# A change to a kernel

A Trainium2 kernel in raw Bass. Each change is traced through the code before it is run; then its result is given, and at the end why.

## The inputs

From the reference program:

~~~python
D_MODEL = 1024
BATCH = 1
SEQ = 1024
DEPTH = 1
GMLP_WIDTH = D_MODEL
GMLP_GROUPS = 8
GMLP_GROUP_DIM = GMLP_WIDTH // GMLP_GROUPS
GMLP_CHUNK = 128
HGRN_HEADS = 8
HGRN_DK = 128
HGRN_DV = D_MODEL // HGRN_HEADS
HGRN_KEY_WIDTH = HGRN_HEADS * HGRN_DK
HGRN_VAL_WIDTH = HGRN_HEADS * HGRN_DV
HGRN_CHUNK = 64
HGRN_SCALE = HGRN_DK ** -0.5
N_BRANCHES = 2
D_FF = -(-(8 * D_MODEL) // (3 * 256)) * 256
IN_SIZES = (GMLP_WIDTH, GMLP_WIDTH, HGRN_KEY_WIDTH, HGRN_KEY_WIDTH,
            HGRN_VAL_WIDTH, HGRN_VAL_WIDTH, D_MODEL, D_MODEL)
IN_WIDTH = sum(IN_SIZES)
NORM_EPS = 1e-6
kernel_name = "gmlp_hgrn2_gated_hybrid_block"
_drawn_inputs = setup_inputs
def setup_inputs(seed: int = 0) -> dict:
    key = jax.random.key(seed)
    ks = jax.random.split(key, 16)
    f32 = jnp.float32
    def normal(k, shape, scale):
        return jax.random.normal(k, shape, f32) * scale
    return {
        "x": normal(ks[0], (BATCH, SEQ, D_MODEL), 1.0),
        "norm_mix_g": 1.0 + normal(ks[1], (DEPTH, D_MODEL), 0.05),
        "w_in": normal(ks[2], (DEPTH, D_MODEL, IN_WIDTH), D_MODEL ** -0.5),
        "gmlp_ln_g": 1.0 + normal(ks[3], (DEPTH, GMLP_WIDTH), 0.05),
        "gmlp_ln_b": normal(ks[4], (DEPTH, GMLP_WIDTH), 0.02),
        "gmlp_w_s": normal(ks[5], (DEPTH, GMLP_GROUPS, GMLP_CHUNK, GMLP_CHUNK), GMLP_CHUNK ** -0.5),
        "gmlp_b_s": 1.0 + normal(ks[6], (DEPTH, GMLP_GROUPS, GMLP_CHUNK), 0.1),
        "hgrn_lb_table": normal(ks[7], (DEPTH + 1, HGRN_KEY_WIDTH), 0.5),
        "hgrn_norm_g": 1.0 + normal(ks[8], (DEPTH, HGRN_DV * HGRN_HEADS), 0.05),
        "w_branch_a": normal(ks[9], (DEPTH, GMLP_WIDTH, D_MODEL), GMLP_WIDTH ** -0.5),
        "w_branch_b": normal(ks[10], (DEPTH, HGRN_VAL_WIDTH, D_MODEL), HGRN_VAL_WIDTH ** -0.5),
        "w_out": normal(ks[11], (DEPTH, D_MODEL, D_MODEL), D_MODEL ** -0.5),
        "norm_ffn_g": 1.0 + normal(ks[12], (DEPTH, D_MODEL), 0.05),
        "w_gate_up": normal(ks[13], (DEPTH, D_MODEL, 2 * D_FF), D_MODEL ** -0.5),
        "w_down": normal(ks[14], (DEPTH, D_FF, D_MODEL), D_FF ** -0.5),
        "norm_final_g": 1.0 + normal(ks[15], (D_MODEL,), 0.05),
    }
def setup_inputs(seed=0):
    import zlib
    import numpy as np
    out = dict(_drawn_inputs(seed))
    spreads = {}
    factors = {'gmlp_ln_g': 4.974,
     'gmlp_ln_b': 24.535,
     'hgrn_norm_g': 3.755,
     'gmlp_b_s': 2.959,
     'norm_ffn_g': 2.784}
    for name, (base, spread) in spreads.items():
        noise = np.random.default_rng([zlib.crc32(name.encode()), seed]).standard_normal(out[name].shape)
        drawn = base * np.exp(spread * noise) if base else spread * noise
        out[name] = __import__('jax').numpy.asarray(drawn.astype(out[name].dtype))
    for name, factor in factors.items():
        out[name] = (out[name] * factor).astype(out[name].dtype)
    return out
~~~

## The kernel

This version passes the check below. Parts that the changes do not touch are left out, as marked.

~~~python
from contextlib import ExitStack
import concourse.bass as bass
from concourse import mybir
F32 = mybir.dt.float32
F32R = mybir.dt.float32r
I32 = mybir.dt.int32
ACT = mybir.ActivationFunctionType
ALU = mybir.AluOpType
P = 128
T = 1024
H = T // 2
D = 1024
KC = D // P
HEADS = 8
CH = 64
NCH = T // CH
NSC = T // P
D_FF = -(-(8 * D) // (3 * 256)) * 256
FC = D_FF // P
EPS = 1e-6
DK_SCALE = float(P) ** -0.5
PARTS = [8, 7, 7]
assert sum(PARTS) == FC
N_HEAD = 0
N_GATE_B = N_HEAD + 4 * HEADS
N_OUT_B = N_GATE_B + KC
N_V = N_OUT_B + KC
N_U = N_V + KC
N_GATE_A = N_U + KC
N_MERGE = N_GATE_A + 2 * KC
N_PART = []
# ... lines 32 to 35 left out
N_BLOCKS = _n
POOL_SQUARES = 3
V_MIX, V_LB0, V_LB1, V_HG, V_LNG, V_LNB, V_FFN, V_FIN = range(8)
def build(nc, x_t, w_stream, vectors, w_spatial, b_spatial, out_t):
    with ExitStack() as ctx:
        def sb(name, shape, dt=F32, stack=ctx):
            return stack.enter_context(nc.sbuf_tensor(name, shape, dt))
        def sem(name):
            return ctx.enter_context(nc.semaphore(name))
# ... lines 45 to 54 left out
        inv_rms = sb("inv_rms", [P, T])
# ... lines 56 to 66 left out
        def alias(name, shape, dt=F32):
            with nc.sbuf_tensor(name, shape, dt) as t:
                return t
# ... lines 70 to 78 left out
            def hb(name, shape=(P, T)):
                return sb(name, list(shape), F32, heads)
# ... lines 81 to 102 left out
        proj = [ctx.enter_context(nc.psum_tensor(f"proj{i}", [P, T], F32)) for i in range(2)]
        ps_a = ctx.enter_context(nc.psum_tensor("ps_a", [P, T], F32))
        ps_b = ctx.enter_context(nc.psum_tensor("ps_b", [P, T], F32))
        w_loaded = [sem(f"w_loaded{i}") for i in range(2)]
        w_hi_ready, w_lo_ready = sem("w_hi_ready"), sem("w_lo_ready")
        proj_done = sem("proj_done")
# ... lines 109 to 128 left out
        qry_ready, dec_ready, dec2_ready = sem("qry_ready"), sem("dec_ready"), sem("dec2_ready")
        exp_mid, exp_out = sem("exp_mid"), sem("exp_out")
        k_mid_ready, q_mid_ready = sem("k_mid_ready"), sem("q_mid_ready")
        k_end_ready, q_cum_ready = sem("k_end_ready"), sem("q_cum_ready")
        k_out_ready, q_sc_ready = sem("k_out_ready"), sem("q_sc_ready")
        i_feat_ready, i_tok_ready, k_tok_ready = sem("i_feat_ready"), sem("i_tok_ready"), sem("k_tok_ready")
        i_turned, k_turned = sem("i_turned"), sem("k_turned")
# ... lines 136 to 160 left out
        def f32(ap):
            return ap.bitcast(F32)
        def chunks(t2d):
            return t2d.rearrange("p (c t) -> p c t", t=CH)
        def later(k):
            return not isinstance(k, int) or k > 0
        def stepped(engine, count, body):
            body(0)
            with engine.Fori(1, count) as k:
                body(k)
        halves = [slice(0, H), slice(H, T)]
        def supers(t2d):
            return t2d.rearrange("p (c t) -> p c t", t=P)
        tail_tokens = [slice(0, H), slice(H, H + H // 2), slice(H + H // 2, T)]
        last_parts = PARTS[-1]
        n_tail = N_PART[-1] + 2 * last_parts
        def tail_weight(c):
            if c < 2:
                return w_hi[c][:, 0:last_parts, :], w_lo[c][:, 0:last_parts, :]
            return tuple(t[:, c - 2, 0:last_parts * P].rearrange("p (k n) -> p k n", n=P) for t in (ffn_hi, h_lo))
        def tail_bank(q, s):
            return proj[q // 2 % 2][:, q % 2 * H:q % 2 * H + (s.stop - s.start)]
        act_before = [sum(PARTS[:i]) for i in range(len(PARTS))]
        @block.sync
# ... lines 185 to 200 left out
        def _(pool):
# ... lines 202 to 220 left out
            nc.gpsimd.affine_select(out=spatial_t[:], in_=spatial_t[:], compare_op=ALU.is_ge, fill=0.0, base=0,
                                    pattern=[[0, KC], [1, P]], channel_multiplier=-1).then_inc(const_ready, 1)
            pool.wait_ge(proj_done, 2 * N_V)
            pool.dma_start(b_bcast[:].rearrange("p g t -> p (g t)"),
                           b_spatial.broadcast_to([P, KC * P])).then_inc(bsp_loaded, 16)
            pool.wait_ge(proj_done, 2 * N_MERGE)
            for c in range(KC):
                pool.dma_start(resid[:, c, :], x_t[:, c, :]).then_inc(x_again[c], 16)
        @block.scalar
        def _(act):
            def split_hi(n, i):
                act.wait_ge(w_loaded[i], 8 * (n - i) + 16)
                if not isinstance(n, int) or n >= 2:
                    act.wait_ge(proj_done, 2 * n - 2)
                nc.scalar.copy(w_hi[i][:], w_raw[i][:]).then_inc(w_hi_ready, 1)
            def rms_guess(s, count):
                act.wait_ge(ve_ready, count)
                nc.scalar.activation(inv_rms[:, s], work[0][:, s], ACT.Abs_reciprocal_sqrt).then_inc(r0_ready, 1)
            act.wait_ge(const_ready, 1)
            nc.scalar.copy(ones_r[:], ones[:]).then_inc(ones_rounded, 1)
            act.wait_ge(vec_loaded, 16)
            for c in range(KC):
                act.wait_ge(x_loaded[c], 16)
                nc.scalar.activation(h_hi[:, c, :], x_in[:, c, :], ACT.Copy,
                                     scale=vecs[:, V_MIX, c:c + 1]).then_inc(h_hi_ready, 1)
                if c == 0:
                    split_hi(0, 0)
                if c == 2:
                    act.wait_ge(lb_step, 3)
                    nc.scalar.activation(lb_tmp[:, 1:3, :], lb_tmp[:, 1:3, :], ACT.Exp).then_inc(lb_exp, 1)
                if c == 3:
                    split_hi(1, 1)
                for q in range(POOL_SQUARES, KC):
                    if c == min(q + 1, KC - 1):
                        nc.scalar.activation(squares[:, q, :], x_in[:, q, :], ACT.Square).then_inc(sq_ready, 1)
            split_hi(2, 0)
            rms_guess(slice(0, T), 1)
            def gate_b(c):
                act.wait_ge(gb_scaled, c + 1)
                nc.scalar.activation(merged[:, c, :], merged[:, c, :], ACT.Sigmoid).then_inc(gate_b_ready, 1)
            def head(h, own=True):
                n = 4 * h
                small = later(h)
                if later(h):
                    split_hi(n + 1, 1)
                if small:
                    split_hi(n + 2, 0)
                if own:
                    act.wait_ge(f_scaled, h + 1)
                    nc.scalar.activation(fgt[:], fgt[:], ACT.Sigmoid).then_inc(sig_ready, 1)
                    act.wait_ge(key_ready, h + 1)
                    nc.scalar.activation(fgt[:], fgt[:], ACT.Ln).then_inc(logf_ready, 1)
                else:
                    gate_b(0)
                if own:
                    act.wait_ge(last_ready, h + 1)
                    if small:
                        act.wait_ge(q_sc_ready, 2 * h)
                    nc.scalar.activation(dec[:], chunks(cum[:])[:, :, CH - 1], ACT.Exp).then_inc(dec_ready, 1)
                    if small:
                        act.wait_ge(diag_done, h)
                    nc.scalar.activation(k_mid[:], fgt[:], ACT.Exp, scale=-1.0).then_inc(exp_mid, 1)
                    nc.scalar.activation(q_mid[:], fgt[:], ACT.Exp).then_inc(exp_mid, 1)
                else:
                    gate_b(1)
                split_hi(n + 3, 1)
                if own:
                    if small:
                        act.wait_ge(cross_done, h)
                        act.wait_ge(k_out_ready, 2 * h)
                    nc.scalar.activation(k_end[:], to_last[:], ACT.Exp).then_inc(exp_out, 1)
                    nc.scalar.activation(q_cum[:], cum[:], ACT.Exp).then_inc(exp_out, 1)
                else:
                    gate_b(2)
                if small:
                    act.wait_ge(o_done, h)
                    if not isinstance(h, int) or h >= 2:
                        act.wait_ge(o_ready, h - 1)
                    nc.scalar.activation(o_sq[:], ps_b[:], ACT.Square).then_inc(osq_ready, 1)
                    act.wait_ge(osq_ready, h)
                    nc.scalar.copy(o_sq_hi[:], o_sq[:]).then_inc(osq_hi_ready, 1)
                split_hi(n + 4, 0)
                if small:
                    act.wait_ge(ove_ready, h)
                    nc.scalar.activation(k_tok[:], o_sq[:], ACT.Abs_reciprocal_sqrt).then_inc(or0_ready, 1)
                if own:
                    act.wait_ge(g_scaled, h + 1)
                    nc.scalar.activation(s_gate[:], s_gate[:], ACT.Silu).then_inc(gate_ready, 1)
                else:
                    gate_b(3)
# ... lines 311 to 314 left out
            act.wait_ge(q_sc_ready, 2 * HEADS)
            head(HEADS, own=False)
            act.wait_ge(o_ready, HEADS)
            for k in range(4):
                split_hi(N_GATE_B + 5 + k, 1 - k % 2)
                for j in range(2):
                    nc.scalar.copy(o_hi[:, 2 * k + j, :], o_raw[:, 2 * k + j, :]).then_inc(o_hi_ready, 1)
                gate_b(4 + k)
            with act.Fori(0, KC // 2) as k:
                for i in range(2):
                    split_hi(2 * k + (N_OUT_B + 1 + i), 1 - i)
            def v_pair(k):
                for i in range(2):
                    split_hi(2 * k + (N_V + 1 + i), 1 - i)
                    act.wait_ge(v_scaled, 2 * k + (i + 1))
                    nc.scalar.activation(work[i][:], work[i][:], ACT.Gelu_apprx_tanh).then_inc(vg_ready, 1)
            stepped(act, KC // 2, v_pair)
            def copy_a(g):
                act.wait_ge(a_raw_ready, g + 1)
                nc.scalar.copy(a_hi[:, g, :], work[1][:]).then_inc(a_hi_ready, 1)
            def u_pair(k):
                for i in range(2):
                    g = 2 * k + i
                    split_hi(g + (N_U + 1), 1 - i)
                    if i or later(k):
                        copy_a(g - 1)
                    else:
                        act.wait_ge(stat_step, 1)
                        nc.scalar.activation(ln_r[:], ln_ve[:], ACT.Abs_reciprocal_sqrt).then_inc(ln_r0_ready, 1)
                    act.wait_ge(u_scaled, g + 1)
                    nc.scalar.activation(work[0][:], work[0][:], ACT.Gelu_apprx_tanh).then_inc(ug_ready, 1)
            stepped(act, KC // 2, u_pair)
            def a_step(j):
                split_hi(2 * j + (N_GATE_A + 1), 1)
                if not later(j):
                    copy_a(KC - 1)
                act.wait_ge(ga_scaled, j + 1)
                nc.scalar.activation(work[2][:], work[2][:], ACT.Sigmoid).then_inc(gate_a_ready, 1)
                split_hi(2 * j + (N_GATE_A + 2), 0)
            stepped(act, KC, a_step)
            for c in range(KC):
                act.wait_ge(m_ready, c + 1)
                nc.scalar.copy(h_hi[:, c, :], merged[:, c, :]).then_inc(m_hi_ready, 1)
            for c in range(KC):
                split_hi(c + (N_MERGE + 1), 1 - c % 2)
                act.wait_ge(x1_ready, c + 1)
                nc.scalar.activation(ffn_hi[:, c, :], resid[:, c, :], ACT.Copy,
                                     scale=vecs[:, V_FFN, c:c + 1]).then_inc(ffn_hi_ready, 1)
                if c:
                    act.wait_ge(ssq_step, c)
                nc.scalar.activation(work[1][:], resid[:, c, :], ACT.Square).then_inc(x1_sq, 1)
            for p, parts in enumerate(PARTS):
                def ff_step(j):
                    n = N_PART[p] + 2 * j
                    k = act_before[p] + j
                    split_hi(n + 1, 1)
                    if p == 0 and not later(j):
                        rms_guess(slice(0, T), 2)
                    act.wait_ge(ff_scaled, k + 1)
                    nc.scalar.activation(work[0][:], work[0][:], ACT.Silu).then_inc(silu_ready, 1)
                    split_hi(n + 2, 0)
                    act.wait_ge(act_raw, k + 1)
                    nc.scalar.copy(act_hi[:, j, :], work[1][:]).then_inc(act_hi_ready, 1)
                stepped(act, parts, ff_step)
                n_down = N_PART[p] + 2 * parts
                if p < len(PARTS) - 1:
                    with act.Fori(0, KC // 2) as k:
                        for i in range(2):
                            split_hi(2 * k + (n_down + 1 + i), 1 - i)
            split_hi(n_tail + 1, 1)
            def tail_hi(c):
                act.wait_ge(w_loaded[c % 2], 8 * (n_tail + c - c % 2) + 16)
                nc.scalar.copy(tail_weight(c)[0], w_raw[c % 2][:, 0:last_parts, :]).then_inc(w_hi_ready, 1)
            for c in range(2, 6):
                tail_hi(c)
            act.wait_ge(act_lo_ready, FC)
            for part, s in enumerate(tail_tokens):
                for c in range(KC):
                    q = KC * part + c
                    act.wait_ge(down_ready, KC * (len(PARTS) - 1) + q + 1)
                    if c:
                        act.wait_ge(ssq_step, KC + (KC - 1) * part + c)
                    nc.scalar.activation(work[1][:, s], resid[:, c, s], ACT.Square).then_inc(x1_sq, 1)
                    if q < 2:
                        tail_hi(6 + q)
                    if part and c == 1:
                        rms_guess(tail_tokens[part - 1], 2 + part)
            rms_guess(tail_tokens[-1], 2 + len(tail_tokens))
        @block.vector
        def _(dve):
            def split_lo(n, i):
                dve.wait_ge(w_hi_ready, n + 1)
                if not isinstance(n, int) or n >= 2:
                    dve.wait_ge(proj_done, 2 * n - 2)
                nc.vector.tensor_tensor(w_lo[i][:], w_raw[i][:], f32(w_hi[i][:]), ALU.subtract
                                        ).then_inc(w_lo_ready, 1)
            def inverse_rms(s, count, between=None):
                dve.wait_ge(ssq_done, count)
                nc.vector.tensor_scalar(work[0][:, s], ps_a[:, s], 1.0 / D, EPS, ALU.mult, ALU.add
                                        ).then_inc(ve_ready, 1)
                if between is not None:
                    between()
                dve.wait_ge(r0_ready, count)
                nc.vector.tensor_tensor(work[2][:, s], inv_rms[:, s], inv_rms[:, s], ALU.mult).then_inc(newton, 1)
                dve.wait_ge(newton, 2 * count - 1)
                nc.vector.scalar_tensor_tensor(out=work[2][:, s], in0=work[0][:, s], scalar=-0.5, in1=work[2][:, s],
                                               op0=ALU.mult, op1=ALU.mult).then_inc(newton, 1)
                dve.wait_ge(newton, 2 * count)
                nc.vector.scalar_tensor_tensor(out=inv_rms[:, s], in0=work[2][:, s], scalar=1.5, in1=inv_rms[:, s],
                                               op0=ALU.add, op1=ALU.mult).then_inc(rms_ready, 1)
                dve.wait_ge(rms_ready, count)
            def times_inv_rms(out, i, scaled):
                scale_tile(out, proj[i], scaled)
            def scale_tile(out, ps, scaled):
                nc.vector.tensor_tensor(out, ps[:], inv_rms[:], ALU.mult).then_inc(scaled, 1)
            nc.vector.memset(keep[:], 1.0).then_inc(lb_step, 1)
            nc.vector.memset(scores[:], 0.0).then_inc(lb_step, 1)
# ... lines 432 to 438 left out
            def add_squares(c):
                dve.wait_ge(sq_ready, c - POOL_SQUARES + 1)
                if c > POOL_SQUARES + 1:
                    dve.wait_ge(ssq_first, c - POOL_SQUARES - 1)
                nc.vector.tensor_tensor(squares[:, POOL_SQUARES, :], squares[:, POOL_SQUARES, :],
                                        squares[:, c, :], ALU.add).then_inc(ssq_first, 1)
            for c in range(KC):
                dve.wait_ge(h_hi_ready, c + 1)
                nc.vector.scalar_tensor_tensor(out=h_lo[:, c, :], in0=x_in[:, c, :], scalar=vecs[:, V_MIX, c:c + 1],
                                               in1=f32(h_hi[:, c, :]), op0=ALU.mult, op1=ALU.subtract
                                               ).then_inc(h_lo_ready, 1)
                if c == 0:
                    split_lo(0, 0)
                if c == 3:
                    split_lo(1, 1)
                if c - 1 > POOL_SQUARES + 1:
                    add_squares(c - 2)
            add_squares(KC - 2)
            add_squares(KC - 1)
            dve.wait_ge(sq_pool, 2 * POOL_SQUARES - 1)
            dve.wait_ge(ssq_first, KC - POOL_SQUARES - 1)
            nc.vector.tensor_tensor(squares[:, 0, :], squares[:, 0, :], squares[:, POOL_SQUARES, :], ALU.add
                                    ).then_inc(ssq_first, 1)
            dve.wait_ge(lb_exp, 2)
            nc.vector.tensor_tensor(lb_tmp[:, 3, :], lb_tmp[:, 1, :], lb_tmp[:, 2, :], ALU.add).then_inc(lb_step, 1)
            dve.wait_ge(lb_step, 4)
            nc.vector.reciprocal(lb_tmp[:, 3, :], lb_tmp[:, 3, :]).then_inc(lb_step, 1)
            dve.wait_ge(lb_step, 5)
            nc.vector.tensor_tensor(lb[:], lb_tmp[:, 1, :], lb_tmp[:, 3, :], ALU.mult).then_inc(lb_step, 1)
            dve.wait_ge(lb_step, 6)
            nc.vector.tensor_scalar(one_minus_lb[:], lb[:], -1.0, 1.0, ALU.mult, ALU.add).then_inc(lb_step, 1)
            dve.wait_ge(lb_step, 7)
            inverse_rms(slice(0, T), 1, between=lambda: split_lo(2, 0))
            def head(h, own=True):
                n = 4 * h
                small = later(h)
                if small:
                    split_lo(n + 1, 1)
                if small:
                    dve.wait_ge(i_turned, h)
                    if not isinstance(h, int) or h >= 2:
                        dve.wait_ge(o_ready, h - 1)
                    nc.vector.tensor_copy(i_tok[:], ps_a[:]).then_inc(i_tok_ready, 1)
                dve.wait_ge(proj_done, 2 * n + 2)
                if own:
                    if small:
                        dve.wait_ge(exp_mid, 2 * h)
                    times_inv_rms(fgt[:], 0, f_scaled)
                else:
                    times_inv_rms(merged[:, 0, :], 0, gb_scaled)
                if small:
                    split_lo(n + 2, 0)
                    dve.wait_ge(k_turned, h)
                    nc.vector.tensor_copy(k_tok[:, 0:T - P], ps_b[:, 0:T - P]).then_inc(k_tok_ready, 1)
                if own:
                    dve.wait_ge(sig_ready, h + 1)
                    nc.vector.tensor_scalar(fgt[:], fgt[:], one_minus_lb[:, bass.ds(h, 1)], lb[:, bass.ds(h, 1)], ALU.mult, ALU.add
                                            ).then_inc(f_ready, 1)
                    dve.wait_ge(f_ready, h + 1)
                    nc.vector.tensor_scalar(key[:], fgt[:], -1.0, 1.0, ALU.mult, ALU.add).then_inc(key_ready, 1)
                if own:
                    dve.wait_ge(logf_ready, h + 1)
                    if small:
                        dve.wait_ge(exp_out, 2 * h)
                    nc.vector.tensor_tensor_scan(cum[:], keep[:], fgt[:], 0.0, ALU.mult, ALU.add
                                                 ).then_inc(cum_ready, 1)
                    dve.wait_ge(cum_ready, h + 1)
                    nc.vector.tensor_tensor(chunks(fgt[:]), chunks(cum[:]),
                                            chunks(cum[:])[:, :, CH // 2 - 1:CH // 2].broadcast_to([P, NCH, CH]),
                                            ALU.subtract).then_inc(mid_ready, 1)
                    nc.vector.tensor_tensor(chunks(to_last[:]),
                                            chunks(cum[:])[:, :, CH - 1:CH].broadcast_to([P, NCH, CH]),
                                            chunks(cum[:]), ALU.subtract).then_inc(last_ready, 1)
                if small:
                    dve.wait_ge(ds_done, h)
                    if not isinstance(h, int) or h >= 2:
                        dve.wait_ge(o_done, h - 1)
                    ds = supers(ps_a[:])
                    nc.vector.tensor_copy(state[:, 0, :], ds[:, 0, :]).then_inc(state_step, 1)
                    for c in range(1, NSC - 1):
                        dve.wait_ge(state_step, (NSC - 1) * (h - 1) + c)
                        nc.vector.scalar_tensor_tensor(out=state[:, c, :], in0=state[:, c - 1, :],
                                                       scalar=dec2[:, c:c + 1], in1=ds[:, c, :],
                                                       op0=ALU.mult, op1=ALU.add).then_inc(state_step, 1)
                dve.wait_ge(proj_done, 2 * n + 4)
                if own:
                    if small:
                        dve.wait_ge(q_cum_ready, h)
                    nc.vector.scalar_tensor_tensor(out=qry[:], in0=proj[1][:], scalar=DK_SCALE, in1=inv_rms[:],
                                                   op0=ALU.mult, op1=ALU.mult).then_inc(qry_ready, 1)
                else:
                    times_inv_rms(merged[:, 1, :], 1, gb_scaled)
                if small:
                    dve.wait_ge(const_ready, 3)
                    dve.wait_ge(diag_done, h)
                    nc.vector.copy_predicated(scores[:], causal[:].bitcast(I32)[:, None, :].broadcast_to([P, NSC, P]),
                                              supers(ps_b[:])).then_inc(diag_ready, 1)
                split_lo(n + 3, 1)
                if own:
                    dve.wait_ge(exp_mid, 2 * h + 1)
                    nc.vector.tensor_tensor(k_mid[:], k_mid[:], key[:], ALU.mult).then_inc(k_mid_ready, 1)
                    dve.wait_ge(exp_mid, 2 * h + 2)
                    dve.wait_ge(qry_ready, h + 1)
                    nc.vector.tensor_tensor(q_mid[:], q_mid[:], qry[:], ALU.mult).then_inc(q_mid_ready, 1)
                if small:
                    dve.wait_ge(cross_done, h)
                    dve.wait_ge(diag_ready, h)
                    nc.vector.tensor_copy(scores[0:CH, :, CH:P],
                                          ps_a[0:CH, 0:H].rearrange("p (c t) -> p c t", t=CH)
                                          ).then_inc(cross_ready, 1)
                dve.wait_ge(proj_done, 2 * n + 6)
                if own:
                    if small:
                        dve.wait_ge(i_turned, h)
                    scale_tile(i_feat[:], proj[0] if small else ps_b, i_feat_ready)
                else:
                    times_inv_rms(merged[:, 2, :], 0, gb_scaled)
                if small:
                    dve.wait_ge(osq_hi_ready, h)
                    nc.vector.tensor_tensor(o_sq_lo[:], o_sq[:], f32(o_sq_hi[:]), ALU.subtract
                                            ).then_inc(osq_lo_ready, 1)
                split_lo(n + 4, 0)
                if own:
                    dve.wait_ge(exp_out, 2 * h + 1)
                    nc.vector.tensor_tensor(k_end[:], k_end[:], key[:], ALU.mult).then_inc(k_end_ready, 1)
                    dve.wait_ge(exp_out, 2 * h + 2)
                    nc.vector.tensor_tensor(q_cum[:], q_cum[:], qry[:], ALU.mult).then_inc(q_cum_ready, 1)
                    dve.wait_ge(dec_ready, h + 1)
                    d = dec[:].rearrange("p (c two) -> p c two", two=2)
# ... lines 568 to 577 left out
                    if small:
                        dve.wait_ge(o_done, h)
                    dve.wait_ge(q_cum_ready, h + 1)
                    nc.vector.tensor_tensor(qs[:, :, 1, :], qc[:, :, 1, :],
                                            d[:, :, 0:1].broadcast_to([P, NSC, CH]), ALU.mult).then_inc(q_sc_ready, 1)
                    nc.vector.tensor_tensor(dec2[:], d[:, :, 0], d[:, :, 1], ALU.mult).then_inc(dec2_ready, 1)
                    nc.vector.tensor_copy(qs[:, :, 0, :], qc[:, :, 0, :]).then_inc(q_sc_ready, 1)
                if small:
# ... lines 586 to 601 left out
                    nc.vector.tensor_tensor(o_raw[:, h - 1, :], o_raw[:, h - 1, :], k_tok[:], ALU.mult
                                            ).then_inc(o_ready, 1)
                dve.wait_ge(proj_done, 2 * n + 8)
                if own:
                    times_inv_rms(s_gate[:], 1, g_scaled)
                else:
# ... lines 608 to 610 left out
            with dve.Fori(2, HEADS) as h:
                head(h)
            head(HEADS, own=False)
            with dve.Fori(0, 2) as k:
                for i in range(2):
                    split_lo(2 * k + (N_GATE_B + 5 + i), 1 - i)
                    for j in range(2):
                        c = 4 * k + (2 * i + j)
                        dve.wait_ge(o_hi_ready, c + 1)
                        nc.vector.tensor_tensor(o_lo[:, c, :], o_raw[:, c, :], f32(o_hi[:, c, :]), ALU.subtract
                                                ).then_inc(o_lo_ready, 1)
                    dve.wait_ge(proj_done, 4 * k + (2 * (N_GATE_B + 4 + i) + 2))
                    times_inv_rms(merged[:, 2 * k + (4 + i), :], i, gb_scaled)
            with dve.Fori(0, KC // 2) as k:
                for i in range(2):
                    split_lo(2 * k + (N_OUT_B + 1 + i), 1 - i)
                    dve.wait_ge(proj_done, 4 * k + (2 * (N_OUT_B + i) + 2))
                    dve.wait_ge(gate_b_ready, 2 * k + (i + 1))
                    nc.vector.tensor_tensor(merged[:, 2 * k + i, :], proj[i][:], merged[:, 2 * k + i, :], ALU.mult
                                            ).then_inc(part_ready, 1)
            v_rows = v_tok[:]
            def take_v(j, ps):
                dve.wait_ge(v_turned, j + 1)
                nc.vector.tensor_copy(v_rows[:, j, :, :], supers(ps[:])).then_inc(v_tok_ready, 1)
            def group_stats(part):
                dve.wait_ge(v_tok_ready, 4 * part + 4)
                for t in range(NSC):
                    nc.vector.bn_stats(stats[:, t, part, :], v_rows[:, 4 * part:4 * part + 4, t, :]
                                       ).then_inc(bn_step, 1)
            def v_pair(k):
                for i in range(2):
                    split_lo(2 * k + (N_V + 1 + i), 1 - i)
                    if i or later(k):
                        take_v(2 * k + (i - 1), [ps_b, ps_a][i])
                    else:
                        dve.wait_ge(rowsum_done, 1)
                        dve.wait_ge(bsp_loaded, 16)
                        for g in range(KC):
                            nc.vector.scalar_tensor_tensor(out=mix_bias[:, g, :], in0=supers(ps_b[:])[:, g, :],
                                                           scalar=vecs[:, V_LNB, g:g + 1], in1=b_bcast[:, g, :],
                                                           op0=ALU.mult, op1=ALU.add).then_inc(bias_ready, 1)
                    if isinstance(k, int) and k == KC // 2 - 1 and i == 0:
                        group_stats(0)
                    if later(k):
                        dve.wait_ge(v_turned, 2 * k + (i - 1))
                    dve.wait_ge(proj_done, 4 * k + (2 * (N_V + i) + 2))
                    times_inv_rms(work[i][:], i, v_scaled)
            stepped(dve, KC // 2 - 1, v_pair)
# ... lines 659 to 692 left out
            def u_pair(k):
                for i in range(2):
                    g = 2 * k + i
                    split_lo(g + (N_U + 1), 1 - i)
                    if i or later(k):
                        mix(g - 1, [ps_b, ps_a][i])
                    else:
# ... lines 700 to 704 left out
                    nc.vector.tensor_tensor(supers(work[2][:]), supers(work[2][:]),
                                            ln_r[:, :, None].broadcast_to([P, NSC, P]), ALU.mult
                                            ).then_inc(z_ready, 1)
                    dve.wait_ge(proj_done, 2 * g + (2 * N_U + 2))
                    if not (i or later(k)):
                        dve.wait_ge(v_turned, KC)
                    times_inv_rms(work[0][:], i, u_scaled)
            stepped(dve, KC // 2, u_pair)
            def a_step(j):
                split_lo(2 * j + (N_GATE_A + 1), 1)
                if not later(j):
                    mix(KC - 1, ps_b)
                dve.wait_ge(proj_done, 4 * j + (2 * N_GATE_A + 2))
                times_inv_rms(work[2][:], 0, ga_scaled)
                split_lo(2 * j + (N_GATE_A + 2), 0)
                if isinstance(j, int) and j == KC - 1:
                    for c in range(KC - 1):
                        merged_low(c)
                dve.wait_ge(proj_done, 4 * j + (2 * N_GATE_A + 4))
                dve.wait_ge(gate_a_ready, j + 1)
                nc.vector.tensor_tensor(work[0][:], proj[1][:], work[2][:], ALU.mult).then_inc(ya_ready, 1)
                dve.wait_ge(ya_ready, j + 1)
                nc.vector.tensor_tensor(merged[:, j, :], merged[:, j, :], work[0][:], ALU.add).then_inc(m_ready, 1)
            def merged_low(c):
                dve.wait_ge(m_hi_ready, c + 1)
                nc.vector.tensor_tensor(merged_lo[:, c, :], merged[:, c, :], f32(h_hi[:, c, :]), ALU.subtract
                                        ).then_inc(m_lo_ready, 1)
            stepped(dve, KC - 1, a_step)
            a_step(KC - 1)
            merged_low(KC - 1)
            for c in range(KC):
                split_lo(N_MERGE + 1 + c, 1 - c % 2)
                dve.wait_ge(proj_done, 2 * (N_MERGE + c) + 2)
                dve.wait_ge(x_again[c], 16)
                nc.vector.tensor_tensor(resid[:, c, :], proj[c % 2][:], resid[:, c, :], ALU.add).then_inc(x1_ready, 1)
                dve.wait_ge(ffn_hi_ready, c + 1)
                nc.vector.scalar_tensor_tensor(out=h_lo[:, c, :], in0=resid[:, c, :], scalar=vecs[:, V_FFN, c:c + 1],
                                               in1=f32(ffn_hi[:, c, :]), op0=ALU.mult, op1=ALU.subtract
                                               ).then_inc(ffn_lo_ready, 1)
                dve.wait_ge(x1_sq, c + 1)
                if c:
                    dve.wait_ge(ssq_step, c)
                    nc.vector.tensor_tensor(work[0][:], work[0][:], work[1][:], ALU.add).then_inc(ssq_step, 1)
                else:
                    nc.vector.tensor_copy(work[0][:], work[1][:]).then_inc(ssq_step, 1)
            for p, parts in enumerate(PARTS):
                def ff_step(j):
                    n = N_PART[p] + 2 * j
                    k = act_before[p] + j
                    split_lo(n + 1, 1)
                    if p == 0 and not later(j):
                        inverse_rms(slice(0, T), 2)
                    dve.wait_ge(proj_done, 2 * n + 2)
                    times_inv_rms(work[0][:], 0, ff_scaled)
                    split_lo(n + 2, 0)
                    dve.wait_ge(silu_ready, k + 1)
                    nc.vector.tensor_tensor(work[0][:], work[0][:], inv_rms[:], ALU.mult).then_inc(silu_scaled, 1)
                    dve.wait_ge(silu_scaled, k + 1)
                    dve.wait_ge(proj_done, 2 * n + 4)
                    nc.vector.tensor_tensor(work[1][:], proj[1][:], work[0][:], ALU.mult).then_inc(act_raw, 1)
                    dve.wait_ge(act_hi_ready, k + 1)
                    nc.vector.tensor_tensor(act_lo[:, j, :], work[1][:], f32(act_hi[:, j, :]), ALU.subtract
                                            ).then_inc(act_lo_ready, 1)
                stepped(dve, parts, ff_step)
                n_down = N_PART[p] + 2 * parts
                if p < len(PARTS) - 1:
                    with dve.Fori(0, KC // 2) as k:
                        for i in range(2):
                            split_lo(2 * k + (n_down + 1 + i), 1 - i)
                            dve.wait_ge(proj_done, 4 * k + (2 * (n_down + i) + 2))
                            nc.vector.tensor_tensor(resid[:, 2 * k + i, :], proj[i][:], resid[:, 2 * k + i, :], ALU.add
                                                    ).then_inc(down_ready, 1)
            def tail_lo(c):
                dve.wait_ge(w_hi_ready, n_tail + c + 1)
                hi, lo = tail_weight(c)
                nc.vector.tensor_tensor(lo, w_raw[c % 2][:, 0:last_parts, :], f32(hi), ALU.subtract
                                        ).then_inc(w_lo_ready, 1)
            def store_ready(s, c):
                nc.vector.scalar_tensor_tensor(out=resid[:, c, s], in0=resid[:, c, s],
                                               scalar=vecs[:, V_FIN, c:c + 1], in1=inv_rms[:, s],
                                               op0=ALU.mult, op1=ALU.mult).then_inc(out_ready, 1)
            split_lo(n_tail + 1, 1)
            for c in range(2, 4):
                tail_lo(c)
            for part, s in enumerate(tail_tokens):
                for c in range(KC):
                    q = KC * part + c
                    dve.wait_ge(tail_done, q + 1)
                    nc.vector.tensor_tensor(resid[:, c, s], tail_bank(q, s), resid[:, c, s], ALU.add
                                            ).then_inc(down_ready, 1)
                    if part == 0 and c + 4 < KC:
                        tail_lo(c + 4)
                    if c < KC - 1:
# ... lines 798 to 802 left out
                        else:
                            nc.vector.tensor_copy(work[0][:, s], work[1][:, s]).then_inc(ssq_step, 1)
                    if part and c == 1:
                        inverse_rms(tail_tokens[part - 1], 2 + part)
                    if part and 2 <= c < 6:
                        for cc in (2 * c - 4, 2 * c - 3):
                            store_ready(tail_tokens[part - 1], cc)
            inverse_rms(tail_tokens[-1], 2 + len(tail_tokens))
            for c in range(KC):
                store_ready(tail_tokens[-1], c)
        @block.tensor
        def _(pe):
            def products(out, hi, lo, i, k, s, last_k=KC - 1):
                nc.tensor.matmul(out[:, s], w_hi[i][:, k, :], hi[:, k, s], start=(k == 0), stop=False)
                nc.tensor.matmul(out[:, s], w_hi[i][:, k, :], lo[:, k, s], start=False, stop=False)
                return nc.tensor.matmul(out[:, s], w_lo[i][:, k, :], hi[:, k, s], start=False, stop=(k == last_k))
            def wait_block(n, free=None):
                pe.wait_ge(w_hi_ready, n + 1)
                pe.wait_ge(w_lo_ready, n + 1)
                if free is not None:
                    pe.wait_ge(*free)
            def half_block(n, i, half, hi, lo, free=None, chunks_in=KC, between=None, out=None):
                if half == 0:
                    wait_block(n, free)
                for k in range(chunks_in):
                    if between is not None and k == between[0]:
                        between[1]()
                    last = products(out or proj[i], hi, lo, i, k, halves[half], chunks_in - 1)
                last.then_inc(proj_done, 1)
            def full_block(n, i, hi, lo, free=None, chunks_in=KC, wait_chunk=None):
                if wait_chunk is None:
                    half_block(n, i, 0, hi, lo, free=free, chunks_in=chunks_in)
                    half_block(n, i, 1, hi, lo, chunks_in=chunks_in)
                else:
                    wait_block(n, free)
                    for k in range(chunks_in):
                        wait_chunk(k)
                        for s in halves:
                            last = products(proj[i], hi, lo, i, k, s, chunks_in - 1)
                            if k == chunks_in - 1:
                                last.then_inc(proj_done, 1)
            def first_blocks():
                lead = KC // 2
# ... lines 846 to 849 left out
                for i, k in order:
                    if i == 0:
                        pe.wait_ge(h_hi_ready, k + 1)
                        pe.wait_ge(h_lo_ready, k + 1)
                    elif k == 0:
                        wait_block(1)
                    if (i, k) == (0, KC - 1):
                        pe.wait_ge(const_ready, 1)
                        sum_squares(squares[:, 0, :], ssq_first, KC - POOL_SQUARES)
                    for s in halves:
                        last = products(proj[i], h_hi, h_lo, i, k, s)
                        if k == KC - 1:
                            last.then_inc(proj_done, 1)
            def tail_squares(part):
                s = tail_tokens[part]
                pe.wait_ge(ssq_step, KC + (KC - 1) * (part + 1))
                nc.tensor.matmul(ps_a[:, s], ones[:], work[0][:, s], start=True, stop=False)
                pe.wait_ge(x1_sq, KC + KC * (part + 1))
                nc.tensor.matmul(ps_a[:, s], ones[:], work[1][:, s], start=False, stop=True).then_inc(ssq_done, 1)
            def sum_squares(tile, ready, count):
                pe.wait_ge(ready, count)
                for s in halves:
                    last = nc.tensor.matmul(ps_a[:, s], ones[:], tile[:, s], start=True, stop=True)
                last.then_inc(ssq_done, 1)
            def head(h, own=True):
                n = 4 * h
                small = later(h)
                first = isinstance(h, int) and h == 0
                def slot(b, half):
                    if own:
                        free = [(i_feat_ready, h), (g_scaled, h), (f_scaled, h + 1), (qry_ready, h + 1)][b]
                    else:
                        free = [(i_feat_ready, HEADS), (g_scaled, HEADS), (gb_scaled, 1), (gb_scaled, 2)][b]
                    if first and b < 2:
                        if b == half == 0:
                            first_blocks()
                    elif first and b == 2:
                        half_block(n + b, 0, half, h_hi, h_lo, out=ps_b)
                    else:
                        half_block(n + b, b % 2, half, h_hi, h_lo, free=free)
# ... lines 890 to 922 left out
                if small:
                    pe.wait_ge(state_step, (NSC - 1) * h)
                    pe.wait_ge(k_end_ready, h)
                    pe.wait_ge(q_cum_ready, h)
                    for c in range(NSC):
                        last = nc.tensor.matmul(ps_a[0:CH, CH * c:CH * c + CH], chunks(k_end[:])[:, 2 * c, :],
# ... lines 929 to 959 left out
            def yb_pair(k):
                for i in range(2):
                    def wait_o(c):
                        pe.wait_ge(o_hi_ready, c + 1)
                        pe.wait_ge(o_lo_ready, c + 1)
                    full_block(2 * k + (N_OUT_B + i), i, o_hi, o_lo,
                               free=(part_ready, 2 * k + (i - 1)) if later(k) else (gb_scaled, KC - 1 + i),
                               wait_chunk=None if later(k) or i else wait_o)
            stepped(pe, KC // 2, yb_pair)
            def turn_v(j, i):
                pe.wait_ge(vg_ready, j + 1)
                if later(j):
                    pe.wait_ge(v_tok_ready, j)
                ps = [ps_a, ps_b][i]
                for c in range(NSC):
                    last = nc.tensor.transpose(supers(ps[:])[:, c, :], supers(work[i][:])[:, c, :], ident[:])
                last.then_inc(v_turned, 1)
# ... lines 977 to 992 left out
            def mixing(g, i):
                pe.wait_ge(z_ready, g + 1)
                if later(g):
                    pe.wait_ge(mix_ready, g)
                else:
                    pe.wait_ge(v_tok_ready, KC - 1)
                ps = [ps_a, ps_b][i]
                for c in range(NSC):
                    rhs = spatial_t[:, g, :]
                    last = nc.tensor.matmul(supers(ps[:])[:, c, :], supers(work[2][:])[:, c, :], rhs,
                                            start=True, stop=True)
                last.then_inc(mixed_done, 1)
            def u_pair(k):
                for i in range(2):
                    n = 2 * k + (N_U + i)
                    free = (u_scaled, 2 * k + (i - 1)) if later(k) else (v_scaled, KC - 1 + i)
                    half_block(n, i, 0, h_hi, h_lo, free=free,
                               between=None if i or later(k) else (4, lambda: turn_v(KC - 1, 1)))
                    if i or later(k):
                        mixing(2 * k + (i - 1), 1 - i)
                    half_block(n, i, 1, h_hi, h_lo)
            stepped(pe, KC // 2, u_pair)
            def a_step(j):
                n = 2 * j + N_GATE_A
                half_block(n, 0, 0, h_hi, h_lo, free=(ga_scaled, j) if later(j) else (u_scaled, KC - 1))
                if not later(j):
                    mixing(KC - 1, 1)
                half_block(n, 0, 1, h_hi, h_lo)
                def wait_a(c):
                    pe.wait_ge(a_hi_ready, c + 1)
                    pe.wait_ge(a_lo_ready, c + 1)
                full_block(n + 1, 1, a_hi, a_lo, free=(ya_ready, j) if later(j) else (u_scaled, KC),
                           wait_chunk=None if later(j) else wait_a)
            stepped(pe, KC, a_step)
            def out_pair(k):
                for i in range(2):
                    def wait_m(c):
                        pe.wait_ge(m_hi_ready, c + 1)
                        pe.wait_ge(m_lo_ready, c + 1)
                    if later(k):
                        free = (x1_ready, 2 * k + (i - 1))
                    else:
                        free = [(ga_scaled, KC), (ya_ready, KC)][i]
                    full_block(2 * k + (N_MERGE + i), i, h_hi, merged_lo, free=free,
                               wait_chunk=None if later(k) or i else wait_m)
            stepped(pe, KC // 2, out_pair)
            def wait_ffn(c):
                pe.wait_ge(ffn_hi_ready, c + 1)
                pe.wait_ge(ffn_lo_ready, c + 1)
            for p, parts in enumerate(PARTS):
# ... lines 1043 to 1062 left out
                def wait_act(c):
                    pe.wait_ge(act_hi_ready, act_before[p] + c + 1)
                    pe.wait_ge(act_lo_ready, act_before[p] + c + 1)
                def down_pair(k):
                    for i in range(2):
                        if later(k):
                            free = (down_ready, 2 * k + (KC * p + i - 1))
                        else:
                            free = [(ff_scaled, done), (act_raw, done)][i]
                        full_block(2 * k + (n_down + i), i, act_hi, act_lo, free=free, chunks_in=parts,
                                   wait_chunk=None if later(k) or i else wait_act)
                stepped(pe, KC // 2, down_pair)
            for part, s in enumerate(tail_tokens):
# ... lines 1076 to 1100 left out
def kernel(x, norm_mix_g, w_in, gmlp_ln_g, gmlp_ln_b, gmlp_w_s, gmlp_b_s, hgrn_lb_table, hgrn_norm_g,
# ... lines 1102 to 1105 left out
    def blocks(w):
        w = np.asarray(w)
        return w.reshape(w.shape[0] // P, P, w.shape[1] // P, P).transpose(2, 1, 0, 3)
# ... lines 1109 to 1144 left out
    args = [nc.dram_tensor(name, a.shape, F32, kind="ExternalInput").ap() for name, a in arrays.items()]
    out_t = nc.dram_tensor("out_t", (P, KC, T), F32, kind="ExternalOutput").ap()
# ... lines 1147 to 1151 left out
~~~

## The check

Each version is built for the chip and then run in the instruction-level simulator with its race detector on. The run must end, and the outputs must be finite and agree with the reference within bounds. A version can fail by a data race, a semaphore race, a deadlock, NaN or inf, wrong values, a read of memory that it has not written, or a refusal by the build. The simulator fills memory that was never written with NaN and refuses most reads of bytes that still belong to an earlier tile.

## Change 1, to the kernel above

~~~diff
--- before.py
+++ after.py
@@ -255,6 +255,7 @@
                         nc.scalar.activation(squares[:, q, :], x_in[:, q, :], ACT.Square).then_inc(sq_ready, 1)
             split_hi(2, 0)
             rms_guess(slice(0, T), 1)
+            split_hi(3, 1)
             def gate_b(c):
                 act.wait_ge(gb_scaled, c + 1)
                 nc.scalar.activation(merged[:, c, :], merged[:, c, :], ACT.Sigmoid).then_inc(gate_b_ready, 1)
@@ -283,7 +284,8 @@
                     nc.scalar.activation(q_mid[:], fgt[:], ACT.Exp).then_inc(exp_mid, 1)
                 else:
                     gate_b(1)
-                split_hi(n + 3, 1)
+                if small:
+                    split_hi(n + 3, 1)
                 if own:
                     if small:
                         act.wait_ge(cross_done, h)
@@ -368,11 +370,11 @@
                     n = N_PART[p] + 2 * j
                     k = act_before[p] + j
                     split_hi(n + 1, 1)
+                    split_hi(n + 2, 0)
                     if p == 0 and not later(j):
                         rms_guess(slice(0, T), 2)
                     act.wait_ge(ff_scaled, k + 1)
                     nc.scalar.activation(work[0][:], work[0][:], ACT.Silu).then_inc(silu_ready, 1)
-                    split_hi(n + 2, 0)
                     act.wait_ge(act_raw, k + 1)
                     nc.scalar.copy(act_hi[:, j, :], work[1][:]).then_inc(act_hi_ready, 1)
                 stepped(act, parts, ff_step)
@@ -469,6 +471,10 @@
             nc.vector.tensor_scalar(one_minus_lb[:], lb[:], -1.0, 1.0, ALU.mult, ALU.add).then_inc(lb_step, 1)
             dve.wait_ge(lb_step, 7)
             inverse_rms(slice(0, T), 1, between=lambda: split_lo(2, 0))
+            def take_query(h):
+                dve.wait_ge(proj_done, 8 * h + 4)
+                nc.vector.scalar_tensor_tensor(out=qry[:], in0=proj[1][:], scalar=DK_SCALE, in1=inv_rms[:],
+                                               op0=ALU.mult, op1=ALU.mult).then_inc(qry_ready, 1)
             def head(h, own=True):
                 n = 4 * h
                 small = later(h)
@@ -488,6 +494,10 @@
                     times_inv_rms(merged[:, 0, :], 0, gb_scaled)
                 if small:
                     split_lo(n + 2, 0)
+                else:
+                    take_query(h)
+                    split_lo(n + 3, 1)
+                if small:
                     dve.wait_ge(k_turned, h)
                     nc.vector.tensor_copy(k_tok[:, 0:T - P], ps_b[:, 0:T - P]).then_inc(k_tok_ready, 1)
                 if own:
@@ -520,20 +530,19 @@
                         nc.vector.scalar_tensor_tensor(out=state[:, c, :], in0=state[:, c - 1, :],
                                                        scalar=dec2[:, c:c + 1], in1=ds[:, c, :],
                                                        op0=ALU.mult, op1=ALU.add).then_inc(state_step, 1)
-                dve.wait_ge(proj_done, 2 * n + 4)
-                if own:
-                    if small:
-                        dve.wait_ge(q_cum_ready, h)
-                    nc.vector.scalar_tensor_tensor(out=qry[:], in0=proj[1][:], scalar=DK_SCALE, in1=inv_rms[:],
-                                                   op0=ALU.mult, op1=ALU.mult).then_inc(qry_ready, 1)
-                else:
+                if own and small:
+                    dve.wait_ge(q_cum_ready, h)
+                    take_query(h)
+                elif not own:
+                    dve.wait_ge(proj_done, 2 * n + 4)
                     times_inv_rms(merged[:, 1, :], 1, gb_scaled)
                 if small:
                     dve.wait_ge(const_ready, 3)
                     dve.wait_ge(diag_done, h)
                     nc.vector.copy_predicated(scores[:], causal[:].bitcast(I32)[:, None, :].broadcast_to([P, NSC, P]),
                                               supers(ps_b[:])).then_inc(diag_ready, 1)
-                split_lo(n + 3, 1)
+                if small:
+                    split_lo(n + 3, 1)
                 if own:
                     dve.wait_ge(exp_mid, 2 * h + 1)
                     nc.vector.tensor_tensor(k_mid[:], k_mid[:], key[:], ALU.mult).then_inc(k_mid_ready, 1)
@@ -753,10 +762,11 @@
                     k = act_before[p] + j
                     split_lo(n + 1, 1)
                     if p == 0 and not later(j):
-                        inverse_rms(slice(0, T), 2)
+                        inverse_rms(slice(0, T), 2, between=lambda: split_lo(n + 2, 0))
                     dve.wait_ge(proj_done, 2 * n + 2)
                     times_inv_rms(work[0][:], 0, ff_scaled)
-                    split_lo(n + 2, 0)
+                    if p or later(j):
+                        split_lo(n + 2, 0)
                     dve.wait_ge(silu_ready, k + 1)
                     nc.vector.tensor_tensor(work[0][:], work[0][:], inv_rms[:], ALU.mult).then_inc(silu_scaled, 1)
                     dve.wait_ge(silu_scaled, k + 1)
~~~

### Trace

1. The diff, hunk by hunk.
 - ACT prologue: adds `split_hi(3, 1)` after `rms_guess(slice(0, T), 1)`. It reads w_raw[1], writes w_hi[1], and touches w_loaded[1], proj_done and w_hi_ready.
 - ACT head: `split_hi(n + 3, 1)` now runs only under `if small`.
 - ACT ff_step: `split_hi(n + 2, 0)` moves ahead of rms_guess and Silu. It touches w_hi[0].
 - DVE: new `take_query(h)`, reading proj[1] and inv_rms, writing qry, incrementing qry_ready.
 - DVE head: the non-small case runs `take_query(h)` and `split_lo(n + 3, 1)` early (qry, w_lo[1]).
 - DVE head: the old query code is split into `own and small` and `not own`. The later split_lo is now under small.
 - DVE ff_step: for p=0, j=0, `split_lo(n + 2, 0)` becomes the `between` of inverse_rms; otherwise it stays in place.

2. Count of w_hi_ready at the start. ACT issues splits 0, 1, 2 and then 3, so w_hi_ready reaches 4. In head(0), small is false: n+1 and n+2 are skipped as before, n+3 is now skipped too, and `split_hi(n + 4, 0)` gives block 4. Head 1 has n=4 and gives 5, 6, 7, 8. A middle head 4 gives 17 to 20. head(HEADS), with later true, gives 33 to 36, and the k loop then starts at N_GATE_B+5 = 37. No block is skipped or doubled.

3. DVE has the same sequence: 0, 1, 2 (between), then in head(0) block 3 in the new else arm, the second site skipped, then block 4. w_lo_ready therefore counts blocks in order. Head 1 runs n+1, n+2, n+3, n+4 once each. The else arm belongs to `if small`, and head(HEADS) is small, so it never enters that arm.

4. Can the early `split_hi(3, 1)` stall for ever? It waits w_loaded[1] >= 8*(3-1)+16 = 32 and proj_done >= 4. Four increments are the two halves of block 0 and of block 1. first_blocks (partly left out) waits on h_hi_ready, h_lo_ready, const_ready, ssq_first and wait_block(1). All of those come from ACT and DVE instructions ahead of the new one. ACT emits rms_guess before this split, so the DVE chain for inv_rms is not held by it. The reload of w_raw[1] is in left-out sync lines; the last reader of its old contents in the printed code is split_lo(1, 1), also already issued before. No cycle shows.

5. Does it overwrite live weights? w_hi[1] holds block 1. proj_done >= 4 means PE has finished block 1, and PE waited w_lo_ready 2 first, which covers DVE's read of w_hi[1] in split_lo(1, 1). `dve.wait_ge(proj_done, 2 * n - 2)` gives w_lo[1] the same threshold, 4. Both overwrites are ordered.

6. DVE's head(0) in its new order: proj_done 2, `times_inv_rms(fgt[:], 0, f_scaled)`, then take_query(0) with `proj_done, 8 * h + 4` = 4, then split_lo(3, 1) on w_hi_ready 4. Neither wait needs anything DVE issues later: ACT produces w_hi 4 before it touches f_scaled. ACT's Sigmoid needs only f_scaled 1, already issued. The later waits on sig_ready and key_ready are intact.

7. Is inv_rms valid for the moved query? inverse_rms ends with `dve.wait_ge(rms_ready, count)`, so the same-engine read after write has a semaphore, which the Trainium skill's VectorE page says the DRAIN does not replace. The operands are one PSUM tensor (proj[1]) and one SBUF tensor with fp32 output to SBUF; this is the same instruction as before and legal.

8. PSUM around take_query(0). PE's next user of proj[1] is block 3 with free `(qry_ready, h + 1)` = 1, so it waits for that read. Block 2 goes to `out=ps_b`, other banks. The PSUM page asks for a guard by bank × quadrant; qry_ready supplies it for proj[1], and ps_b is disjoint.

9. Could qry share bytes with prologue buffers (the alias helper; those lines are left out)? The write now comes before sig_ready, logf_ready and mid_ready. By then DVE has waited proj_done 4, which implies all h_hi and h_lo, the readers of x_in for scaling. add_squares waited the ACT squares up to sq_ready 5, sq_pool 5 covers Pool, ssq_done 1 covers PE's read of squares[:, 0], lb_step 7 the bounds, and r0_ready 1 ACT's read of work[0]. Each reader named here is behind one of these, whatever the overlay is. ACT's moved split reads only w_raw[1].

10. qry consumers at h=0. q_mid's multiply keeps `dve.wait_ge(qry_ready, h + 1)`. The q_cum multiply comes after that on the same queue, so the write is complete there. For h=1 the threshold is 8+4 = 12 = 2*4+4; for h=7 it is 60, equal to 2*28+4. `dve.wait_ge(q_cum_ready, h)` still precedes take_query, so the previous readers of qry are past. In head(HEADS), `elif not own` keeps proj_done 2n+4 and `times_inv_rms(merged[:, 1, :], 1, gb_scaled)`. qry_ready totals 8.

11. ACT ff_step. `split_hi(n + 2, 0)` waits proj_done >= 2n+2, meaning block n complete. The step's own `ff_scaled, k + 1` also needs block n through DVE's `proj_done, 2 * n + 2`, so the move asks for no new PE progress in ordinary trips. w_hi[0] is free because block n was its last user, and PE's wait on w_lo n+1 covers DVE's read. The w_raw[0] reload depends on split_lo(n, 0), issued a step earlier.

12. First trip, p=0, j=0: is there a cycle through the second norm? DVE: split_lo(n+1), ssq_done 2, ve_ready 2, split_lo(n+2) waiting w_hi_ready n+3, then r0_ready 2. ACT: split_hi(n+1), split_hi(n+2) on proj_done 2n+2, rms_guess on ve_ready 2. ACT's split does not wait for ve_ready, and block n uses unnormalised ffn_hi and h_lo. PE's ff_step lines are left out, but wherever the sum lies, its inputs (work[0], ssq_step) were issued before, and block n+1's halves have split_lo(n+1) ahead of the ssq_done wait. No ring closes.

13. Are the DVE splits counted once in ff_step? With p=0, j=0 only `between` runs; for j=1..7 `p or later(j)` is true; for p=1 and 2 p is nonzero. The lambda is called at once, so n is current. Last trip p=2, j=6: n+2 = n_tail, then `split_hi(n_tail + 1, 1)` follows on ACT and `split_lo(n_tail + 1, 1)` on DVE. Order holds.

14. Work buffers in ff_step. The moved splits touch no work tile; between ve_ready and newton, DVE writes only w_lo[0], last read by block n, guarded by proj_done 2n+2.

15. Weighing. No fault was found. The riskiest new access is the early qry write from proj[1] in head(0), closed on the PSUM side by `(qry_ready, h + 1)` and on the read side by `dve.wait_ge(proj_done, 8 * h + 4)`. What remains uncertain is the left-out sync and PE lines. The forecast is that the version passes.

Verdict before the run: it passes the check (chance of passing: 91 in 100).

### Result

The version passed the check.

## Why change 1 passed

A near version failed with a data race:

~~~text
PsumBankConflict: PSUM bank conflict (core 0): DVE READ(ps_b) and the earlier PE WRITE(ps_b) both use PSUM bank 6, partitions 0-31, and nothing orders them: the earlier instruction is PE instruction #122 and engine DVE is only synchronized with PE instructions through #98.
Prior Instruction I-2751 :  PE Matmult out=[dt.float32@ps_b_set:[[1024, 128], [1, 512]]] in=[dt.float32r@h_hi_set+7168:[[8192, 128], [1, 512]], dt.float32r@w_lo0_set+896:[[1024, 128], [1, 128]]] start_tensor_calc=False stop_tensor_calc=True tile_size=(128, 128) tile_position=(0, 0)  update:S[proj_done]++1
[cut]
~~~

From that version to this one:

~~~diff
--- before.py
+++ after.py
@@ -371,9 +371,9 @@
                     k = act_before[p] + j
                     split_hi(n + 1, 1)
+                    split_hi(n + 2, 0)
                     if p == 0 and not later(j):
                         rms_guess(slice(0, T), 2)
                     act.wait_ge(ff_scaled, k + 1)
                     nc.scalar.activation(work[0][:], work[0][:], ACT.Silu).then_inc(silu_ready, 1)
-                    split_hi(n + 2, 0)
                     act.wait_ge(act_raw, k + 1)
                     nc.scalar.copy(act_hi[:, j, :], work[1][:]).then_inc(act_hi_ready, 1)
@@ -498,4 +498,5 @@
                     take_query(h)
                     split_lo(n + 3, 1)
+                if small:
                     dve.wait_ge(k_turned, h)
                     nc.vector.tensor_copy(k_tok[:, 0:T - P], ps_b[:, 0:T - P]).then_inc(k_tok_ready, 1)
@@ -762,8 +763,9 @@
                     split_lo(n + 1, 1)
                     if p == 0 and not later(j):
-                        inverse_rms(slice(0, T), 2)
+                        inverse_rms(slice(0, T), 2, between=lambda: split_lo(n + 2, 0))
                     dve.wait_ge(proj_done, 2 * n + 2)
                     times_inv_rms(work[0][:], 0, ff_scaled)
-                    split_lo(n + 2, 0)
+                    if p or later(j):
+                        split_lo(n + 2, 0)
                     dve.wait_ge(silu_ready, k + 1)
                     nc.vector.tensor_tensor(work[0][:], work[0][:], inv_rms[:], ALU.mult).then_inc(silu_scaled, 1)
~~~

The easiest place to break is the new `else:` arm in DVE's `head`. It splits the old `if small:` body, which held both `split_lo(n + 2, 0)` and the copy of `ps_b` into `k_tok`. This version reopens `if small:` before `dve.wait_ge(k_turned, h)`, so head 0 skips the copy. The near version lacks that line, so the copy falls into the `else:` arm and runs at h = 0. There `k_turned` >= 0 holds at once, while PE computes block 2 with `out=ps_b`.

The message fits: a DVE READ of `ps_b` against a PE write from `h_hi` at 7168 (chunk 7) and `w_lo0`, bank 6, updating `proj_done`, with nothing ordering them. That matmul ends the first half of block 2. `take_query(0)` waits only for `proj_done` 4, blocks 0 and 1.

The rule comes from the message and the PSUM page: two engines on one bank and quadrant need an order. In the kernel before the change the same copy stood under `if small:`, so head 0 never ran it. The early query itself is sound: it waits for `proj_done` 4, and block 3 waits for `qry_ready` 1 before it reuses `proj[1]`. The near version's other two differences do not touch `ps_b`.

The trace in hindsight. The forecast was right. Steps 6 to 8 decided it: head 0's early query waits for `proj_done` 4, and block 3's `(qry_ready, h + 1)` guards `proj[1]`. The recount finds every number right, but one sentence of step 4 overstates: it says that all of `first_blocks`' waits come from ACT and DVE instructions, while the only printed increment of `const_ready` is Pool's, and DVE's last `ssq_first` increment waits for Pool through `sq_pool`. Its conclusion stands, since ACT already waits `const_ready` 1 at its start and no printed Pool wait ahead of the `const_ready` increment depends on the new split. There is a gap: neither step 1 nor step 3 records the reopened `if small:` before `k_turned`. Step 8 calls `ps_b` disjoint without checking that head 0 still skips the `ps_b` copy, which is where the near version failed. Steps 4, 11 and 12 lean on left-out sync or PE lines, and step 9 on a left-out alias layout. The pass settles those doubts for the simulator only; a chip was not run.

To carry over. When an `else:` is inserted in the middle of a guarded body, check which arm each following statement now belongs to, and evaluate its waits at trip 0: a threshold of 0 orders nothing against a PSUM bank that the first trip borrows.
